# A change to a kernel

A Trainium2 kernel in Tile. Each change is traced through the code before it is run; then its result is given, and at the end why.

## The inputs

From the reference program:

~~~python
D_MODEL = 1024
BATCH = 1
SEQ = 512
DEPTH = 1
N_MEM = 256
GDN_HEADS = 8
GDN_DK = 128
GDN_DV = 128
GDN_KW = GDN_HEADS * GDN_DK
GDN_VW = GDN_HEADS * GDN_DV
SHORT_CONV = 4
CHUNK = 64
CONV_CH = D_MODEL
CONV_WIDTH = 31
XATTN_HEADS = 4
XATTN_HD = D_MODEL // XATTN_HEADS
D_FF = 2816
QKV_W = 2 * GDN_KW + GDN_VW
IN_SIZES = (QKV_W, GDN_VW, GDN_HEADS, GDN_HEADS, 2 * CONV_CH, 2 * D_MODEL)
IN_WIDTH = QKV_W + GDN_VW + 2 * GDN_HEADS + 2 * CONV_CH + 2 * D_MODEL
DN_ALPHA = (2 * DEPTH) ** 0.25
DN_BETA = (8 * DEPTH) ** -0.25
LN_EPS = 1e-5
RMS_EPS = 1e-6
kernel_name = "hybrid_gdn_conformer_deepnorm_block"
_first_inputs = setup_inputs
_narrow_inputs = setup_inputs
~~~

The reference program's inputs, by name, type and shape:

~~~text
x: float32 [1, 512, 1024]
mem: float32 [1, 256, 1024]
ffn1_wg: float32 [1, 1024, 2816]
ffn1_wu: float32 [1, 1024, 2816]
ffn1_wd: float32 [1, 2816, 1024]
ln1_g: float32 [1, 1024]
ln1_b: float32 [1, 1024]
w_in: float32 [1, 1024, 8208]
gdn_conv_qkv: float32 [1, 4, 3072]
gdn_a_log: float32 [1, 8]
gdn_dt_bias: float32 [1, 8]
gdn_norm_g: float32 [1, 128]
w_gdn_out: float32 [1, 1024, 1024]
conv_dw_w: float32 [1, 31, 1024]
conv_dw_b: float32 [1, 1024]
conv_ln_g: float32 [1, 1024]
conv_ln_b: float32 [1, 1024]
w_conv_out: float32 [1, 1024, 1024]
b_conv_out: float32 [1, 1024]
w_mix_out: float32 [1, 1024, 1024]
ln2_g: float32 [1, 1024]
ln2_b: float32 [1, 1024]
w_xq: float32 [1, 1024, 1024]
w_xkv: float32 [1, 1024, 2048]
w_xo: float32 [1, 1024, 1024]
ln3_g: float32 [1, 1024]
ln3_b: float32 [1, 1024]
ffn2_wg: float32 [1, 1024, 2816]
ffn2_wu: float32 [1, 1024, 2816]
ffn2_wd: float32 [1, 2816, 1024]
ln4_g: float32 [1, 1024]
ln4_b: float32 [1, 1024]
~~~

## The kernel

This version passes the check below. Parts that the changes do not touch are left out, as marked.

~~~python
from contextlib import ExitStack, contextmanager
import numpy as np
import concourse.bass as bass
import concourse.tile as tile
from concourse import mybir
F32 = mybir.dt.float32
F32R = mybir.dt.float32r
AF = mybir.ActivationFunctionType
ALU = mybir.AluOpType
AX = mybir.AxisListType
PSUM = bass.MemoryType.PSUM
DRAM = bass.MemoryType.DRAM
P = 128
SEQ = 512
D = 1024
KT = D // P
# ... lines 17 to 22 stand in the diff
CW = 31
PAD = CW - 1
CPAGE = 544
NCHK = SEQ // P
LATE = 20000
PACE = dict(k=(6.6, 1.6, 4.6, 2.8), i=(37.5, 2, 3, 2, 2.3, 2, 2.5), b=(7.8, 1.25), s=(3.2, 2.1, 2.2, 1.8, 2.4, 2.1, 2.2, 1.5, 1.5, 3), q=(8, 5.5), v=(7.2,))
SLIP = 0
PAIRS = (2, 1)
GLU = 8 - sum(PAIRS)
WB = 4
BANKS = dict(prep=2, inv=1, scan=1)
LN_EPS = 1e-5
RMS_EPS = 1e-6
ALPHA = 2.0 ** 0.25
# ... lines 37 to 48 left out
def bc(ap, shape):
    return ap.broadcast_to(shape)
def paced(steps, waits):
    for _, w in zip(steps, waits, strict=True):
        yield w
class Agenda:
    def __init__(self):
        self.now, self.jobs = 0, []
    def start(self, chain):
        self._go([self.now, chain])
    def _go(self, job):
        w = next(job[1], None)
        if w is not None:
            job[0] += w
            self.jobs.append(job)
    def step(self):
        due = [j for j in self.jobs if j[0] <= self.now]
        for j in sorted(due, key=lambda j: j[0]):
            self.jobs.remove(j)
            j[0] = max(j[0], self.now - SLIP)
            self._go(j)
    def finish(self):
        while self.jobs:
# ... lines 72 to 91 stand in the diff
                pl = pool.tile([P, page], F32R, name=f"wl{i}_{j}", tag=tl, bufs=bufs)
            wh, wl = (t[:, j % page:j % page + step] for t in (ph, pl))
            kn.split(wh, wl, w[:, j:j + step])
# ... lines 95 to 122 stand in the diff
    def during(self, t):
        if self.to_x and t >= 2:
            self.to_stream(t - 2)
    def after(self, half, t, ps):
        nc = self.kn.nc
        hs = slice(half * 512, (half + 1) * 512)
        r, st = self.rows[t], self.stats[t]
        nc.vector.scalar_tensor_tensor(r[:, hs], r[:, hs], self.scale, ps, op0=ALU.mult, op1=ALU.add)
        nc.vector.bn_stats(st[:, half], r[:, hs])
# ... lines 132 to 148 stand in the diff
        for hf in range(2):
            tp = kn.gp()
            for c in range(4):
# ... lines 152 to 158 stand in the diff
    def __init__(self, kn, hi, lo):
        self.kn, self.hi, self.lo = kn, hi, lo
    def during(self, t):
        pass
    def after(self, half, t, ps):
# ... lines 164 to 182 stand in the diff
        self.mh = self.par[:, NPAR:NPAR + 8]
    def load_consts(self):
        nc = self.nc
        self.in_order(nc.sync.dma_start(self.con, self.a["con"]))
        self.in_order(nc.sync.dma_start(self.par[:, 0:NPAR], self.a["par"]))
        self.zs = []
        for i in range(4):
            z = self.dr.tile([8 * (16 * SEQ + 16)], F32, name=f"zs{i}")
            self.in_order(nc.sync.dma_start(z, self.a["zero"]))
            self.zs.append(z)
        nc.vector.memset(self.mh, -0.5)
    def in_order(self, ins):
        if self.first_loads:
            self.tc.keep_in_program_order(ins)
    def nm(self, s):
        self.n += 1
        return f"{s}_{self.n}"
    def psum(self, tag):
        return self.ps.tile([P, 512], F32, name=self.nm(tag), tag=tag, bufs=self.banks[tag])
    def acc(self):
        return self.accp.tile([P, 512], F32, name=self.nm("acc"), tag="acc", bufs=4)
    def gp(self):
        return self.psum("gp")
    @contextmanager
    def psum_pool(self, name, **banks):
        with self.tc.tile_pool(name=name, bufs=1, space=PSUM, reuse_waits="tile") as self.ps:
            self.banks = banks
            yield
    @contextmanager
    def pages(self, name):
        with self.tc.tile_pool(name=name, bufs=1, reuse_waits="tile") as big, \
                self.tc.tile_pool(name=name + "s", bufs=1, reuse_waits="tile") as small:
            yield big, small
    def split(self, hi, lo, src):
        self.nc.scalar.copy(hi, src)
        self.nc.vector.tensor_tensor(lo, src, hi.bitcast(F32), op=ALU.subtract)
    def pcol(self, c, n=1):
        return self.par[:, c:c + n]
    def pin(self, ins, cols):
        if self.agenda:
            self.tc.keep_in_program_order(ins)
            self.agenda.now += max(cols, P) / 2400
    def mm(self, out, **kw):
        self.pin(self.nc.tensor.matmul(out, **kw), out.shape[-1] * (1 if kw["lhsT"].dtype == F32R else 4))
    def transpose4(self, out, src):
        for c in range(4):
            s = slice(c * P, (c + 1) * P)
            self.pin(self.nc.tensor.transpose(out[:, s], src[:, s], self.ident), 2 * P)
    def a_steps(self, ps, w, xh, xl, lo, hi, nk=KT):
        for k in range(nk):
            wh, wl = w(k * P, (k + 1) * P)
            self.mm(ps[:, lo:hi], lhsT=wh, rhs=xh(k, lo, hi), start=(k == 0), stop=False)
            self.mm(ps[:, lo:hi], lhsT=wl, rhs=xh(k, lo, hi), start=False, stop=False)
            self.mm(ps[:, lo:hi], lhsT=wh, rhs=xl(k, lo, hi), start=False, stop=(k == nk - 1))
            yield k
    def a_mm(self, ps, w, xh, xl, lo, hi, mid=None):
# ... lines 239 to 248 stand in the diff
        self.a_mm(ps, self.W.next(), xh, xl, 0, n)
        return ps
    def a_four_first(self, between):
        xh, xl = self.x_hi, self.x_lo
        ws = [self.W.next() for _ in range(4)]
        ps = [self.acc() for _ in range(4)]
        for i, (p, w) in enumerate(zip(ps, ws)):
            self.a_mm(p, w, xh, xl, 0, 256, between.get(i))
        for p, w in zip(ps, ws):
            self.a_mm(p, w, xh, xl, 256, 512)
        return ps
    def b_mm(self, ps, w, k2, th, tl, first, last):
        wh, wl = w(k2 * 512, (k2 + 1) * 512)
        mm = self.nc.tensor.matmul
        mm(ps, lhsT=th, rhs=wh, start=first, stop=False)
        mm(ps, lhsT=th, rhs=wl, start=False, stop=False)
        mm(ps, lhsT=tl, rhs=wh, start=False, stop=last)
    def b_form(self, nk, hi, lo, ln, nt=NT, tail=4, ahead=None):
        nch = nk // 2
        if ahead:
            self.W.place(nk, *ahead)
        for half in range(2):
            ps = [(self.acc if half == 0 else self.gp)() for _ in range(nt)]
            if half and ahead:
                self.W.fill(nch + ahead[0])
            nt_out = min(nch, tail if half else 1)
            for ci in range(nch - nt_out):
                w = self.W.next()
                for k2 in range(2):
                    k = 2 * ci + k2
                    for t in range(nt):
                        ts = slice(t * P, (t + 1) * P)
                        self.b_mm(ps[t], w, k2, hi(k)[:, ts], lo(k)[:, ts], k == 0, False)
            ws = [self.W.next() for _ in range(nt_out)]
            for t in range(nt):
                ts = slice(t * P, (t + 1) * P)
                for j, w in enumerate(ws):
                    for k2 in range(2):
                        k = 2 * (nch - nt_out + j) + k2
                        self.b_mm(ps[t], w, k2, hi(k)[:, ts], lo(k)[:, ts], k == 0, k == nk - 1)
# ... lines 289 to 307 stand in the diff
                    g, u = self.first[2 * f:2 * f + 2]
                else:
                    g, u = self.a_tile(), self.a_tile()
                s = pool.tile([P, SEQ], F32, name=self.nm("s"), tag="s", bufs=2)
                nc.scalar.activation(s, g, AF.Silu)
                nc.vector.tensor_tensor(s, s, u, op=ALU.mult)
                h = pool.tile([P, SEQ], F32R, name=self.nm("hh"), tag="hh", bufs=FT)
                l = pool.tile([P, SEQ], F32R, name=self.nm("hl"), tag="hl", bufs=FT)
# ... lines 316 to 324 stand in the diff
                self.first = ln.rest()
    def gating(self, mp, ab):
        nc = self.nc
        absb = mp.tile([16, SEQ], F32, name="absb", tag="ug0", bufs=1)
        nc.scalar.copy(absb, ab[0:16, :])
        tp = self.psum("prep")
        for c in range(NCHK):
            nc.tensor.transpose(tp[:, c * 16:(c + 1) * 16], absb[:, c * P:(c + 1) * P], self.ident[0:16, 0:16])
        tv = tp[:, 0:64].rearrange("p (c n) -> p c n", n=16)
        sh = [P, NCHK, HEADS]
        def new(s):
            return self.small.tile(sh, F32, name=self.nm(s), tag=s, bufs=1)
        av, sp, e, d, s, s2, p = (new(x) for x in ("ga", "gsp", "ge", "gd", "gs", "gs2", "gpl"))
        self.beta, self.eg, self.edec, self.egl, self.g = (new(x) for x in ("beta", "eg", "edec", "egl", "g"))
        V = nc.vector
        V.tensor_tensor(av, tv[:, :, 0:8], bc(self.pcol(C_DTB, 8).unsqueeze(1), sh), op=ALU.add)
        nc.scalar.activation(e, av, AF.Abs)
        nc.scalar.activation(e, e, AF.Exp, scale=-1.0)
        V.tensor_scalar(d, e, 2.0, None, op0=ALU.add)
        V.reciprocal(d, d)
        V.tensor_tensor(s, e, d, op=ALU.mult)
        V.tensor_tensor(s2, s, s, op=ALU.mult)
        V.tensor_scalar(p, s2, 1.0 / 15.0, None, op0=ALU.mult)
        for q in (13, 11, 9, 7, 5, 3):
            V.scalar_tensor_tensor(p, p, 1.0 / q, s2, op0=ALU.add, op1=ALU.mult)
        V.scalar_tensor_tensor(p, p, 1.0, s, op0=ALU.add, op1=ALU.mult)
        V.tensor_scalar(sp, av, 0.0, None, op0=ALU.max)
        V.scalar_tensor_tensor(sp, p, 2.0, sp, op0=ALU.mult, op1=ALU.add)
        ea = self.small.tile([P, HEADS], F32, name="ea", tag="ea", bufs=1)
        nc.scalar.activation(ea, self.pcol(C_ALOG, 8), AF.Exp)
        V.scalar_tensor_tensor(self.g, sp, -1.0, bc(ea.unsqueeze(1), sh), op0=ALU.mult, op1=ALU.mult)
        nc.scalar.activation(e, tv[:, :, 8:16], AF.Exp, scale=-1.0)
        V.tensor_scalar(e, e, 1.0, None, op0=ALU.add)
        V.reciprocal(self.beta, e)
        self.gh, self.gl = (self.small.tile(sh, F32R, name=n, tag=n, bufs=1) for n in ("gh", "gl"))
        self.split(self.gh, self.gl, self.g)
        self.later = mp.tile([P, P], F32R, name="later", tag="later", bufs=1)
        nc.scalar.copy(self.later, self.con[:, K_V:K_V + P])
        gf = self.g.rearrange("p c h -> p (c h)")
        cs = self.psum("prep")
        for j, k in enumerate((K_U, K_V, K_ONE)):
            nc.tensor.matmul(cs[:, j * 32:(j + 1) * 32], lhsT=self.con[:, k:k + P], rhs=gf, start=True, stop=True)
        for j, t in enumerate((self.eg, self.edec, self.egl)):
            nc.scalar.activation(t.rearrange("p c h -> p (c h)"), cs[:, j * 32:(j + 1) * 32], AF.Exp)
    def decay(self, mp, h):
        nc = self.nc
        ps = self.psum("prep")
        for i, (eng, g) in enumerate(((nc.vector, self.gh), (nc.vector, self.gl))):
            ug = mp.tile([P, NCHK, P], F32R, name=self.nm("ug"), tag=f"ug{i}", bufs=1)
            eng.tensor_tensor(ug, bc(self.con[:, K_U:K_U + P].unsqueeze(1), [P, NCHK, P]),
                              bc(g[:, :, h:h + 1].bitcast(F32), [P, NCHK, P]), op=ALU.mult)
# ... lines 376 to 379 left out
        nc.gpsimd.tensor_tensor(d3, d3, bc(self.con[:, K_U:K_U + P].unsqueeze(1), [P, NCHK, P]), op=ALU.mult)
        return dd
    def conv4(self, ps, dst, mt):
        nc = self.nc
        w = lambda j: self.pcol(C_SC + 4 * mt + j)
        nc.scalar.activation(dst, ps, AF.Copy, scale=w(3))
        for j in (2, 1, 0):
            o = 3 - j
            nc.vector.scalar_tensor_tensor(dst[:, o:], ps[:, :SEQ - o], w(j), dst[:, o:], op0=ALU.mult, op1=ALU.add)
        nc.scalar.activation(dst, dst, AF.Silu)
    def pool_pin(self, ins):
        if self.agenda:
            self.tc.keep_in_program_order(ins)
# ... lines 393 to 400 left out
    def scaled(self, hp, tag, bufs, src, s):
        t = hp.tile([P, SEQ], F32, name=self.nm(tag), tag=tag, bufs=bufs)
        for c in range(NCHK):
            self.nc.scalar.activation(t[:, c * P:(c + 1) * P], src[:, c * P:(c + 1) * P], AF.Copy, scale=s[:, c:c + 1])
        return t
    def head_k(self, hp, h, ps, dd, st):
# ... lines 407 to 416 left out
        nc.vector.tensor_scalar(rk, rk, RMS_EPS, None, op0=ALU.add)
        self.rsqrt(rk)
        nc.vector.tensor_tensor(skb, rk, self.beta[:, :, h], op=ALU.mult)
        nc.vector.tensor_tensor(skg, skb, self.eg[:, :, h], op=ALU.mult)
        nc.vector.tensor_tensor(skd, rk, self.edec[:, :, h], op=ALU.mult)
        kb = hp.tile([P, SEQ], F32, name=self.nm("kb"), tag="tmp", bufs=4)
        nc.vector.tensor_tensor(kb.rearrange("p (c d) -> p c d", d=P), tk.rearrange("p (c d) -> p c d", d=P),
                                bc(skb.unsqueeze(2), [P, NCHK, P]), op=ALU.mult)
        ktok = hp.tile([P, SEQ], F32, name=self.nm("ktok"), tag="ktok", bufs=3)
        nc.scalar.copy(ktok, tk)
# ... lines 427 to 430 left out
        kbT = hp.tile([P, SEQ], F32, name=self.nm("kbT"), tag="tmp", bufs=4)
        nc.scalar.copy(kbT, tkb)
        d3 = dd.rearrange("p (c i) -> p c i", i=P)
        self.pool_tt(d3, d3, bc(rk.unsqueeze(2), [P, NCHK, P]), ALU.mult)
# ... lines 435 to 437 left out
        for c in range(NCHK):
            s = slice(c * P, (c + 1) * P)
            self.mm(mps[:, s], lhsT=kT[:, s], rhs=kbT[:, s], start=True, stop=True)
        MT = hp.tile([P, SEQ], F32, name=self.nm("MT"), tag="MT", bufs=3)
        nc.vector.tensor_tensor(MT, mps, dd, op=ALU.mult)
# ... lines 443 to 445 left out
        self.pool_tt(bm.rearrange("p (c i) -> p c i", i=P), MT.rearrange("p (c i) -> p c i", i=P),
                     bc(self.con[:, K_M16:K_M16 + P].unsqueeze(1), [P, NCHK, P]), ALU.mult)
        st["bm"] = bm
    def invert_blocks(self, hp, st):
# ... lines 450 to 452 left out
        X = hp.tile([n, B, B], F32, name=self.nm("xb"), tag="xb", bufs=2)
        tmp = hp.tile([n, 64], F32, name=self.nm("xt"), tag="xt", bufs=2)
# ... lines 455 to 472 left out
        for src, tag in ((X, "X"), (XT, "Y")):
# ... lines 474 to 479 left out
    def invert_rest(self, hp, st):
        nc = self.nc
        mm = self.mm
        yield
        X, MT = st["X"], st["MT"]
        Y = st["Y"]
# ... lines 486 to 488 left out
        t1 = self.psum("inv")
        for s in cs:
            mm(t1[:, s], lhsT=bm[:, s], rhs=X[:, s], start=True, stop=True)
        t1s = hp.tile([P, SEQ], F32, name=self.nm("t1"), tag="t1", bufs=2)
# ... lines 493 to 497 left out
        nc.vector.tensor_tensor(X, X, z, op=ALU.subtract)
        nc.vector.transpose(Y, X)
        yield
        G = 32
        g = lambda x, c: x[:, c * G:(c + 1) * G]
        t1 = self.psum("inv")
        t1s = hp.tile([P, SEQ], F32, name=self.nm("t1"), tag="t1", bufs=2)
        lows = [(slice(b, b + G), slice(b + G, b + 2 * G)) for b in (0, 2 * G)]
        for up, lo in lows:
# ... lines 507 to 514 left out
        up, lo = lows[0]
# ... lines 516 to 525 left out
        t1 = self.psum("inv")
# ... lines 527 to 529 left out
        t1s = hp.tile([P, SEQ], F32, name=self.nm("t1"), tag="t1", bufs=2)
# ... lines 531 to 543 left out
        nc.scalar.activation(nwT, nw, AF.Copy, scale=-1.0)
# ... lines 545 to 575 left out
    def scan(self, mp, hp, h, st, ozs):
        nc = self.nc
        mm = self.mm
# ... lines 579 to 637 left out
    def conv_norm(self, mp, cs, t):
        nc = self.nc
        ts = slice(t * P, (t + 1) * P)
        zn = [mp.tile([P, 512], F32, name=self.nm("zn"), tag="a31", bufs=2) for _ in range(2)]
        st = self.small.tile([P, 2, 6], F32, name=self.nm("st"), tag="st", bufs=2)
        mv = self.small.tile([P, 4], F32, name=self.nm("mv"), tag="mv", bufs=2)
        tps = []
        for hf in range(2):
            tp = self.psum("prep")
# ... lines 647 to 653 left out
        for hf in range(2):
# ... lines 655 to 657 left out
        for hf in range(2):
            tp = self.psum(("inv", "scan")[hf])
# ... lines 660 to 665 left out
    def mixers(self, res, dst):
        nc, tc = self.nc, self.tc
        S = 512
        with self.pages("mix") as (mp, self.small), ExitStack() as ctx:
            ctx.enter_context(self.psum_pool("psm", **BANKS))
            self.small.tile([P, 8], F32, name="pad")
# ... lines 672 to 688 left out
            with self.pages("heads") as (hp, self.small2):
                bufs = dict(kT=2, qT=3, ktok=3, MT=3, AT=3, vb=3, X=3, Y=3, tmp=4, z=3, bm=2, t1=2)
                def page(tag, dt=F32):
# ... lines 692 to 696 left out
                def pages(srcs):
                    hi, lo = [], []
                    for s, th, tl in zip(srcs, hi_tags, lo_tags):
                        hi.append(page(th, F32R))
                        lo.append(page(tl, F32R))
                        self.split(hi[-1], lo[-1], s)
                    return hi, lo
# ... lines 704 to 731 left out
                for p in range(HEADS + 2):
# ... lines 733 to 736 left out
                    for _ in range(PAIRS[p] if p < len(PAIRS) else 0):
                        lin = []
                        jobs[1:1] = [lin.append, lambda ps, lin=lin: glu(lin[0], ps)]
                    if p >= 2:
                        jobs.insert(0, lambda ps, p=p: self.head_z(hp, p - 2, ps, sts[p - 2]))
                    for done in jobs:
                        for _ in tile_job(done):
                            agenda.step()
                agenda.finish()
                self.agenda = None
                oh, ol = pages(ozs)
                for t in range(NT):
                    for _ in self.conv_norm(mp, cs, t):
                        for m in (2 * t, 2 * t + 1):
                            ya = self.a_tile(lambda k, a, b: oh[k][:, a:b], lambda k, a, b: ol[k][:, a:b])
                            nc.vector.tensor_tensor(yp[m], yp[m], ya, op=ALU.mult)
                sgc = [gate(t) for t in late]
                ch, cl = pages([c[:, 0:S] for c in cs])
                yh, yl = [], []
                for m in range(8):
                    yc = self.a_tile(lambda k, a, b: ch[k][:, a:b], lambda k, a, b: cl[k][:, a:b])
                    nc.vector.scalar_tensor_tensor(sgc[m], yc, self.pcol(C_BCO + m), sgc[m], op0=ALU.add, op1=ALU.mult)
                    nc.vector.tensor_tensor(yp[m], yp[m], sgc[m], op=ALU.add)
                    h = mp.tile([P, S], F32R, name=self.nm("yh"), tag="dd", bufs=9)
                    l = mp.tile([P, S], F32R, name=self.nm("yl"), tag="c", bufs=8)
                    self.split(h, l, yp[m])
                    yh.append(h)
                    yl.append(l)
            ctx.close()
            with self.psum_pool("psl", gp=4), self.pages("ln2") as (lp, small):
                ln = LayerNorm(self, lp, small, 2, res, ALPHA, LN_EPS, dst, True)
                self.b_form(KT, lambda k: yh[k], lambda k: yl[k], ln)
                self.first = ln.rest()
    def xattn(self, res, dst):
        nc, tc = self.nc, self.tc
        N = NMEM
        with self.psum_pool("psx", gp=4), self.pages("xat") as (xp, small):
            qh, ql = [], []
            def qsplit(ps):
                h = xp.tile([P, SEQ], F32R, name=self.nm("qh"), tag="qh", bufs=8)
                l = xp.tile([P, SEQ], F32R, name=self.nm("ql"), tag="ql", bufs=8)
                self.split(h, l, ps)
                qh.append(h)
                ql.append(l)
            for ps in self.first:
                qsplit(ps)
            for m in range(4, KT):
                qsplit(self.a_tile())
            mh, ml = [], []
            for i in range(4):
# ... lines 787 to 790 left out
                self.split(h, l, ms)
                mh.append(h)
                ml.append(l)
            mhk = lambda k: mh[k // 2][:, (k % 2) * N:(k % 2 + 1) * N]
            mlk = lambda k: ml[k // 2][:, (k % 2) * N:(k % 2 + 1) * N]
            kh = xp.tile([P, KT, N], F32R, name="kh")
            kl = xp.tile([P, KT, N], F32R, name="kl")
            for m in range(KT):
                ps = self.a_tile(lambda k, a, b: mhk(k), lambda k, a, b: mlk(k), N)
                self.split(kh[:, m], kl[:, m], ps[:, 0:N])
            vh = xp.tile([P, 2, D], F32R, name="vh")
            vl = xp.tile([P, 2, D], F32R, name="vl")
            mm = nc.tensor.matmul
            pes, oh, ol = {}, [], []
            def scores(hd):
                pes[hd] = []
                for t in range(NT):
                    ts = slice(t * P, (t + 1) * P)
                    sp = self.acc()
                    for kk in range(2):
                        k = 2 * hd + kk
                        mm(sp[:, 0:N], lhsT=qh[k][:, ts], rhs=kh[:, k], start=(kk == 0), stop=False)
                        mm(sp[:, 0:N], lhsT=qh[k][:, ts], rhs=kl[:, k], start=False, stop=False)
                        mm(sp[:, 0:N], lhsT=ql[k][:, ts], rhs=kh[:, k], start=False, stop=(kk == 1))
                    sm = small.tile([P, 4], F32, name=self.nm("sm"), tag="sm", bufs=8)
                    nc.vector.tensor_reduce(sm[:, 0:1], sp[:, 0:N], axis=AX.X, op=ALU.max)
                    nc.vector.tensor_scalar(sm[:, 1:2], sm[:, 0:1], -1.0 / 16.0, None, op0=ALU.mult)
                    pe = xp.tile([P, N], F32, name=self.nm("pe"), tag="pe", bufs=12)
                    nc.scalar.activation(pe, sp[:, 0:N], AF.Exp, bias=sm[:, 1:2], scale=1.0 / 16.0, accum_out=sm[:, 2:3])
                    nc.vector.reciprocal(sm[:, 3:4], sm[:, 2:3])
                    nc.vector.tensor_scalar(pe, pe, sm[:, 3:4], None, op0=ALU.mult)
                    pes[hd].append(pe)
            def transposed(hd):
                out = []
                pT = [self.gp(), self.gp()]
                for t, pe in enumerate(pes[hd]):
                    for mt in range(2):
                        nc.tensor.transpose(pT[mt][:, t * P:(t + 1) * P], pe[:, mt * P:(mt + 1) * P], self.ident)
                for mt in range(2):
                    h = xp.tile([P, SEQ], F32R, name=self.nm("pth"), tag="mmh", bufs=4)
                    l = xp.tile([P, SEQ], F32R, name=self.nm("ptl"), tag="mml", bufs=4)
                    self.split(h, l, pT[mt])
                    out.append((h, l))
                return out
            def values(hd, pt):
                for f in range(2):
                    fs = slice(hd * 256 + f * P, hd * 256 + (f + 1) * P)
                    op = self.acc()
                    for mt in range(2):
                        h, l = pt[mt]
                        mm(op, lhsT=vh[:, mt, fs], rhs=h, start=(mt == 0), stop=False)
                        mm(op, lhsT=vl[:, mt, fs], rhs=h, start=False, stop=False)
                        mm(op, lhsT=vh[:, mt, fs], rhs=l, start=False, stop=(mt == 1))
                    h = xp.tile([P, SEQ], F32R, name=self.nm("aoh"), tag="qh", bufs=8)
                    l = xp.tile([P, SEQ], F32R, name=self.nm("aol"), tag="ql", bufs=8)
                    self.split(h, l, op)
                    oh.append(h)
                    ol.append(l)
            scores(0)
            self.b_form(KT, mhk, mlk, Keep(self, vh, vl), nt=2, tail=1)
            pts = {}
            for hd in range(1, XH + 2):
                if hd < XH:
                    scores(hd)
                if hd <= XH:
                    pts[hd - 1] = transposed(hd - 1)
                if hd >= 2:
                    values(hd - 2, pts[hd - 2])
            ln = LayerNorm(self, xp, small, 3, res, ALPHA, LN_EPS, dst, True)
            self.b_form(KT, lambda k: oh[k], lambda k: ol[k], ln, ahead=(2, xp, "mmh", "mml", 4))
            self.first = ln.rest()
    def run(self):
# ... lines 863 to 869 stand in the diff
def a_chunks(w):
    k, n = w.shape
    return [np.ascontiguousarray(w[:, m * P:(m + 1) * P].reshape(KT, P, P).transpose(1, 0, 2)).reshape(P, 1024)
            for m in range(n // P)]
def b_chunks(w):
# ... lines 875 to 880 stand in the diff
    con = np.zeros((P, NCON), np.float32)
    i = np.arange(P)
    k, n = i[:, None], i[None, :]
    con[:, K_ID:K_ID + P] = k == n
    con[:, K_U:K_U + P] = k <= n
    con[:, K_V:K_V + P] = k > n
    con[:, K_ONE:K_ONE + P] = 1.0
    con[:, K_M16:K_M16 + P] = (k // 32 == n // 32) & (k // 16 % 2 == 0) & (n // 16 % 2 == 1)
    return con
# ... lines 890 to 902 stand in the diff
    tq, tz, tl, tg, tga, tgc = (a_chunks(m) for m in (qkv, z, lin, gate, ga, gc))
    tab = a_chunks(np.pad(ab, ((0, 0), (0, P - 16))))
    for m in range(GLU):
        if m == 2:
            chunks.extend(tab)
        chunks.extend((tl[m], tg[m]))
    for p in range(HEADS + 2):
        part = [tq[8 + p], tq[p], tq[16 + p]] if p < HEADS else tga[4 * (p - HEADS):4 * (p - HEADS) + 4]
        m = GLU + sum(PAIRS[:p + 1])
        for i in range(PAIRS[p] if p < len(PAIRS) else 0):
            part[1:1] = [tl[m - 1 - i], tg[m - 1 - i]]
        if p >= 2:
            part.insert(0, tz[p - 2])
        chunks.extend(part)
    chunks.extend(a_chunks(w["w_gdn_out"]))
    chunks.extend(tgc)
    chunks.extend(a_chunks(w["w_conv_out"]))
    chunks.extend(b_chunks(w["w_mix_out"]))
    chunks.extend(a_chunks(w["w_xq"]))
    chunks.extend(a_chunks(w["w_xkv"][:, 0:D]))
    chunks.extend(b_chunks(w["w_xkv"][:, D:2 * D]))
    chunks.extend(b_chunks(w["w_xo"]))
    ffn(2)
    par = np.zeros((P, NPAR), np.float32)
    par[:, C_SC:C_SC + 96] = w["gdn_conv_qkv"].reshape(4, 24, P).transpose(2, 1, 0).reshape(P, 96)
    par[:, C_DW:C_DW + 8 * CW] = w["conv_dw_w"].reshape(CW, 8, P).transpose(2, 1, 0).reshape(P, 8 * CW)
# ... lines 929 to 931 left out
    par[:, C_CLB:C_CLB + 8] = tiles_of(w["conv_ln_b"], 8)
    par[:, C_GNG] = w["gdn_norm_g"]
    par[:, C_ALOG:C_ALOG + 8] = w["gdn_a_log"]
    par[:, C_DTB:C_DTB + 8] = w["gdn_dt_bias"]
    x, mem = w["x"][0], w["mem"][0]
    out = {
        "wall": np.stack(chunks),
        "x": np.ascontiguousarray(x),
        "xT": np.ascontiguousarray(x.T.reshape(KT, P, SEQ)),
        "memT": np.ascontiguousarray(mem.T.reshape(4, 2, P, NMEM).transpose(0, 2, 1, 3)).reshape(4, P, 512),
        "con": constants(),
        "par": par,
        "zero": np.zeros(8 * (16 * SEQ + 16), np.float32),
# ... lines 945 to 959 stand in the diff
~~~

## The check

Each version is built for the chip and then run in the instruction-level simulator with its race detector on. The run must end, and the outputs must be finite and agree with the reference within bounds. A version can fail by a data race, a semaphore race, a deadlock, NaN or inf, wrong values, a read of memory that it has not written, or a refusal by the build. The simulator fills memory that was never written with NaN and refuses most reads of bytes that still belong to an earlier tile. Tile gives a tile its slot at its first write; tiles of one tag take their slots in the order in which the code first writes them, while other ready work may be reordered; a deadlock over slots is found when the kernel is built.

## Change 1, to the kernel above

~~~diff
--- before.py
+++ after.py
@@ -17,6 +17,7 @@
 NT = SEQ // P
 DFF = 2816
 FT = DFF // P
+TH = SEQ // 2
 NMEM = 256
 HEADS = 8
 XH = 4
@@ -72,20 +73,20 @@
             self.now = max(self.now, min(j[0] for j in self.jobs))
             self.step()
 class Weights:
-    def __init__(self, kn, n, depth):
-        self.kn, self.n, self.depth = kn, n, depth
+    def __init__(self, kn, seq, depth):
+        self.kn, self.seq, self.n, self.depth = kn, seq, len(seq), depth
         self.made, self.pos, self.tiles, self.places = 0, 0, {}, {}
+        self.limit = self.n
     def _make(self):
         kn, i = self.kn, self.made
         nc = kn.nc
         w = kn.wp.tile([P, 1024], F32, name=f"w{i}", tag="w", bufs=3)
-        pool, th, tl, bufs = self.places.pop(i, (kn.wp, "wh", "wl", WB))
-        step = 1024 if pool is kn.wp and i else 512
+        pool, th, tl, bufs, page = self.places.pop(i, (kn.wp, "wh", "wl", WB, 1024))
+        step = page if i else 512
         for j in range(0, 1024, 1024 if i else 512):
             s = slice(j, j + (1024 if i else 512))
-            kn.in_order(nc.sync.dma_start(w[:, s], kn.a["wall"][i, :, s]))
+            kn.in_order(nc.sync.dma_start(w[:, s], kn.a["wall"][self.seq[i], :, s]))
         parts = []
-        page = 1024 if pool is kn.wp else 512
         for j in range(0, 1024, step):
             if j % page == 0:
                 ph = pool.tile([P, page], F32R, name=f"wh{i}_{j}", tag=th, bufs=bufs)
@@ -95,28 +96,65 @@
             parts.append((wh, wl))
         self.tiles[i] = lambda s, e: tuple(t[:, s % step:(e - 1) % step + 1] for t in parts[s // step])
         self.made += 1
-    def place(self, first, n, pool, th, tl, bufs):
+    def place(self, first, n, pool, th, tl, bufs, page=512):
         for i in range(self.pos + first, self.pos + first + n):
             assert i >= self.made
-            self.places[i] = (pool, th, tl, bufs)
+            self.places[i] = (pool, th, tl, bufs, page)
     def fill(self, n):
-        while self.made < min(self.n, self.pos + n):
+        while self.made < min(self.limit, self.pos + n):
             self._make()
     def next(self):
         self.fill(1 + self.depth)
         t = self.tiles.pop(self.pos)
         self.pos += 1
         return t
+class Quads:
+    TAGS = dict(a="wa", b="wb", c="w", d="wd", s="w")
+    def __init__(self, kn, pool, base, lead):
+        self.kn, self.pool, self.base, self.lead = kn, pool, base, lead
+        self.blocks = {}
+    def block(self, j, name):
+        if (j, name) not in self.blocks:
+            kn, tag = self.kn, self.TAGS[name]
+            pool, bufs = (kn.wp, 3) if tag == "w" else (self.pool, 2)
+            t = pool.tile([P, 1024], F32, name=kn.nm("w" + name), tag=tag, bufs=bufs)
+            if name != "s":
+                kn.in_order(kn.nc.sync.dma_start(t, kn.a["wall"][self.base + 4 * j + "abcd".index(name)]))
+            self.blocks[j, name] = t
+        return self.blocks[j, name]
+    def load(self, j, names):
+        for n in names:
+            self.block(j, n)
+    def sums(self, j):
+        g = self.kn.nc.gpsimd
+        a, c, d, s = (self.block(j, n) for n in "acds")
+        g.tensor_tensor(s, c, d, op=ALU.add)
+        g.tensor_tensor(c, a, c, op=ALU.subtract)
+        g.tensor_tensor(a, s, a, op=ALU.subtract)
+    def last_sum(self, j):
+        a, b = self.block(j, "a"), self.block(j, "b")
+        self.kn.nc.gpsimd.tensor_tensor(b, b, a, op=ALU.subtract)
+    def operand(self, j, p):
+        kn = self.kn
+        if p in "12" and j < self.lead:
+            return kn.W.next()
+        src = self.block(j, {"1": "a", "2": "b", "6": "a", "7": "c", "5": "s", "3": "b", "4": "d"}[p])
+        h = kn.wp.tile([P, 1024], F32R, name=kn.nm("qh"), tag="wh", bufs=WB)
+        l = kn.wp.tile([P, 1024], F32R, name=kn.nm("ql"), tag="wl", bufs=WB)
+        kn.split(h, l, src)
+        return lambda s, e: (h[:, s:e], l[:, s:e])
 class LayerNorm:
-    def __init__(self, kn, pool, small, i, res, scale, eps, dst, to_x):
+    def __init__(self, kn, pool, small, i, res, scale, eps, dst, to_x, tags=("lngb", 2, "row")):
         self.kn, self.pool, self.small, self.eps, self.dst, self.to_x = kn, pool, small, eps, dst, to_x
         self.scale = scale
         nc = kn.nc
-        self.gb = pool.tile([P, 2 * D], F32, name=kn.nm("lngb"), tag="lngb", bufs=1)
-        nc.sync.dma_start(self.gb, kn.a[f"ln{i}"])
+        gtag, gbufs, rtag = tags
+        self.g, self.b = (pool.tile([P, D], F32, name=kn.nm("lngb"), tag=gtag, bufs=gbufs) for _ in range(2))
+        nc.sync.dma_start(self.g, kn.a[f"ln{i}"][:, 0:D])
+        nc.sync.dma_start(self.b, kn.a[f"ln{i}"][:, D:2 * D])
         self.rows, self.stats = [], []
         for t in range(NT):
-            r = pool.tile([P, D], F32, name=kn.nm("row"), tag="row", bufs=NT)
+            r = pool.tile([P, D], F32, name=kn.nm("row"), tag=rtag, bufs=NT)
             nc.sync.dma_start(r, res[t * P:(t + 1) * P, :])
             self.rows.append(r)
             self.stats.append(small.tile([P, 2, 6], F32, name=kn.nm("st"), tag="st", bufs=NT))
@@ -132,17 +170,16 @@
         if half:
             self.normalise(t)
     def normalise(self, t):
-        nc, r, gb = self.kn.nc, self.rows[t], self.gb
+        nc, r = self.kn.nc, self.rows[t]
         mv = self.small.tile([P, 4], F32, name=self.kn.nm("mv"), tag="mv", bufs=NT)
         nc.vector.bn_aggr(mv[:, 0:2], self.stats[t])
         nc.vector.tensor_scalar(mv[:, 2:3], mv[:, 1:2], self.eps, None, op0=ALU.add)
         nc.gpsimd.tensor_tensor(mv[:, 3:4], mv[:, 2:3], self.kn.mh[:, 0:1], op=ALU.pow)
         hs = [slice(0, 512), slice(512, D)]
         for s in hs:
-            nc.vector.scalar_tensor_tensor(r[:, s], r[:, s], mv[:, 0:1], gb[:, s], op0=ALU.subtract, op1=ALU.mult)
-        for i, s in enumerate(hs):
-            nc.vector.scalar_tensor_tensor(r[:, s], r[:, s], mv[:, 3:4], gb[:, D + 512 * i:D + 512 * (i + 1)],
-                                           op0=ALU.mult, op1=ALU.add)
+            nc.vector.scalar_tensor_tensor(r[:, s], r[:, s], mv[:, 0:1], self.g[:, s], op0=ALU.subtract, op1=ALU.mult)
+        for s in hs:
+            nc.vector.scalar_tensor_tensor(r[:, s], r[:, s], mv[:, 3:4], self.b[:, s], op0=ALU.mult, op1=ALU.add)
             nc.sync.dma_start(self.dst[t * P:(t + 1) * P, s], r[:, s])
     def to_stream(self, t):
         kn, r = self.kn, self.rows[t]
@@ -152,7 +189,8 @@
                 k = 4 * hf + c
                 kn.nc.tensor.transpose(tp[:, c * P:(c + 1) * P], r[:, k * P:(k + 1) * P], kn.ident)
             ks = slice(4 * hf, 4 * hf + 4)
-            kn.split(kn.xh[:, t, ks, :], kn.xl[:, t, ks, :], tp.rearrange("p (k t) -> p k t", t=P))
+            ts = slice(t % 2 * P, (t % 2 + 1) * P)
+            kn.split(kn.xh[:, t // 2, ks, ts], kn.xl[:, t // 2, ks, ts], tp.rearrange("p (k t) -> p k t", t=P))
     def rest(self):
         return self.kn.a_four_first({2: lambda: self.to_stream(2), 3: lambda: self.to_stream(3)})
 class Keep:
@@ -164,19 +202,19 @@
         s = slice(half * 512, (half + 1) * 512)
         self.kn.split(self.hi[:, t, s], self.lo[:, t, s], ps)
 class Kern:
-    def __init__(self, nc, tc, ctx, a, nchunks):
-        self.nc, self.tc, self.a = nc, tc, a
+    def __init__(self, nc, tc, ctx, a, seq, quads):
+        self.nc, self.tc, self.a, self.quads = nc, tc, a, quads
         lead = ctx.enter_context(tc.tile_pool(name="lead", bufs=1))
         lead.tile([P, 480], F32, name="lead")
         self.wp = ctx.enter_context(tc.tile_pool(name="wp", bufs=1))
         self.cp = ctx.enter_context(tc.tile_pool(name="cp", bufs=1))
         self.accp = ctx.enter_context(tc.tile_pool(name="accp", bufs=1, space=PSUM))
         self.dr = ctx.enter_context(tc.tile_pool(name="dr", bufs=1, space=DRAM))
-        self.W = Weights(self, nchunks, 2)
+        self.W = Weights(self, seq, 2)
         self.n, self.agenda, self.first_loads = 0, None, False
         cp = self.cp
-        self.xh = cp.tile([P, NT, KT, P], F32R, name="xh")
-        self.xl = cp.tile([P, NT, KT, P], F32R, name="xl")
+        self.xh = cp.tile([P, 2, KT, TH], F32R, name="xh")
+        self.xl = cp.tile([P, 2, KT, TH], F32R, name="xl")
         self.con = cp.tile([P, NCON], F32, name="con")
         self.par = cp.tile([P, 512], F32, name="par")
         self.ident = self.con[:, K_ID:K_ID + P]
@@ -239,10 +277,12 @@
         for k in self.a_steps(ps, w, xh, xl, lo, hi):
             if mid and k == KT // 2:
                 mid()
+    def x_part(self, x, k, lo, hi):
+        return x[:, :, k, :] if hi - lo == SEQ else x[:, lo // TH, k, lo % TH:(hi - 1) % TH + 1]
     def x_hi(self, k, lo, hi):
-        return self.xh[:, lo // P:hi // P, k, :]
+        return self.x_part(self.xh, k, lo, hi)
     def x_lo(self, k, lo, hi):
-        return self.xl[:, lo // P:hi // P, k, :]
+        return self.x_part(self.xl, k, lo, hi)
     def a_tile(self, xh=None, xl=None, n=SEQ):
         xh, xl = xh or self.x_hi, xl or self.x_lo
         ps = self.acc()
@@ -289,19 +329,186 @@
                     if half and j == nt_out // 2:
                         ln.during(t)
                 ln.after(half, t, ps[t])
+    def product(self, bank, w, xh, xl, first):
+        for g in range(2):
+            o = bank[:, g * TH:(g + 1) * TH]
+            for k in range(4):
+                wh, wl = w((4 * g + k) * P, (4 * g + k + 1) * P)
+                for n, (a, b) in enumerate(((wh, xh(k)), (wl, xh(k)), (wh, xl(k)))):
+                    self.tc.keep_in_program_order(self.nc.tensor.matmul(
+                        o, lhsT=a, rhs=b, start=(first and g == k == n == 0), stop=False, skip_group_check=True))
+    def stream_blocks(self, pool):
+        nc = self.nc
+        xh, xl = self.xh, self.xl
+        f = {}
+        def load(n, k0, t0, steps=1):
+            f[n] = pool.tile([P, 4, TH], F32, name=f"x{n}", tag="h", bufs=FT // 2)
+            q = 4 // steps
+            for i in range(0, 4, q):
+                self.in_order(nc.sync.dma_start(
+                    f[n][:, i:i + q], self.a["xT"][k0 + i:k0 + i + q, :, t0:t0 + TH].rearrange("k p t -> p k t")))
+        def raw(n, hf, k0, steps=1):
+            q = 4 // steps
+            for i in range(0, 4, q):
+                self.split(xh[:, hf, k0 + i:k0 + i + q], xl[:, hf, k0 + i:k0 + i + q], f[n][:, i:i + q])
+            return lambda k: xh[:, hf, k0 + k], lambda k: xl[:, hf, k0 + k]
+        def two_parts(t):
+            h = pool.tile([P, 4, TH], F32R, name=self.nm("th"), tag="th", bufs=4)
+            l = pool.tile([P, 4, TH], F32R, name=self.nm("tl"), tag="tl", bufs=4)
+            self.split(h, l, t)
+            return lambda k: h[:, k], lambda k: l[:, k]
+        x = {}
+        load("a", 0, 0, 2)
+        self.W.fill(1)
+        x["1"] = raw("a", 0, 0, 2)
+        load("c", 4, 0)
+        self.W.fill(2)
+        x["2"] = raw("c", 0, 4)
+        load("b", 0, TH)
+        load("d", 4, TH)
+        self.W.fill(4)
+        def combine():
+            V, G = nc.vector, nc.gpsimd
+            t1, t2 = (pool.tile([P, 4, TH], F32, name=self.nm("xt"), tag="h", bufs=FT // 2) for _ in range(2))
+            V.tensor_tensor(t1, f["b"], f["a"], op=ALU.subtract)
+            V.tensor_tensor(t2, f["d"], t1, op=ALU.subtract)
+            x["6"] = two_parts(t2)
+            G.tensor_tensor(f["b"], f["d"], f["b"], op=ALU.subtract)
+            x["7"] = two_parts(f["b"])
+            x["5"] = two_parts(t1)
+            x["3"] = raw("d", 1, 4)
+            G.tensor_tensor(f["c"], f["c"], t2, op=ALU.subtract)
+            x["4"] = two_parts(f["c"])
+        return x, combine
+    def gate_up(self, i, pool, x, combine):
+        nc = self.nc
+        n = FT // 2
+        lead = 2
+        order = [(0, "1"), (0, "2"), (1, "1"), (1, "2"), (0, "6"), (0, "7"), (0, "5"), (1, "6"), (0, "3"), (1, "7"),
+                 (0, "4"), (1, "5"), (2, "1"), (1, "3"), (2, "2"), (1, "4")]
+        for j in range(2, n - 2):
+            order += [(j, "6"), (j, "7"), (j, "5"), (j + 1, "1"), (j, "3"), (j + 1, "2"), (j, "4")]
+        j = n - 2
+        order += [(j, "6"), (j, "7"), (j, "5"), (j + 1, "1"), (j, "3"), (j + 1, "2"), (j + 1, "6"), (j + 1, "7"),
+                  (j + 1, "5"), (j, "4"), (j + 1, "3"), (j + 1, "4")]
+        assert len(order) == len(set(order)) == 7 * n
+        at = {jp: s for s, jp in enumerate(order)}
+        q = Quads(self, pool, self.quads[i], lead)
+        self.W.limit = self.W.pos + 2 * lead
+        ops, hs, X, Y, Z, sv = {}, [], {}, {}, {}, {}
+        def tmp(tag):
+            return pool.tile([P, SEQ], F32, name=self.nm(tag), tag=tag, bufs=2)
+        def add_product(t, o):
+            nc.scalar.activation(t[:, 0:TH], t[:, 0:TH], AF.Silu)
+            nc.vector.tensor_tensor(o, t[:, 0:TH], t[:, TH:SEQ], op=ALU.mult)
+        def ahead(s):
+            for d, what in ((9, "load"), (6, "sums"), (2, "split")):
+                if not s + d < len(order) or s + d < 0:
+                    continue
+                j, p = order[s + d]
+                if what == "load":
+                    if p == "6":
+                        q.load(j, "cd")
+                        if j < lead:
+                            q.load(j, "ab")
+                    elif p in "12" and j >= lead:
+                        q.load(j, "ab"["12".index(p)])
+                elif what == "sums":
+                    if p == "6" and j < lead:
+                        q.sums(j)
+                    elif p == "3":
+                        q.last_sum(j)
+                elif (j, p) not in ops:
+                    ops[j, p] = q.operand(j, p)
+                    if p == "1" and j >= lead:
+                        q.sums(j)
+        for s in range(-9, 0):
+            if s == -4:
+                combine()
+            ahead(s)
+        for s, (j, p) in enumerate(order):
+            ahead(s)
+            if p == "1":
+                X[j] = self.acc()
+            elif p == "2":
+                Y[j] = self.gp()
+            elif p == "7":
+                Z[j] = self.gp()
+            self.product({"1": X, "6": X, "5": X, "3": X, "2": Y, "7": Z, "4": Z}[p][j], ops.pop((j, p)), *x[p],
+                         first=(p in "127"))
+            if p == "1":
+                hs.append(pool.tile([P, 2, SEQ], F32, name=self.nm("h"), tag="h", bufs=FT // 2))
+                sv[j, "p"] = tmp("sp")
+                nc.scalar.copy(sv[j, "p"], X[j])
+            elif p == "2":
+                t = sv[j, "p"]
+                nc.vector.tensor_tensor(t, Y[j], t, op=ALU.add)
+                add_product(t, hs[j][:, 0, 0:TH])
+            elif p == "6":
+                sv[j, "u"] = tmp("su")
+                nc.scalar.copy(sv[j, "u"], X[j])
+            elif p == "5":
+                t = tmp("sw")
+                nc.scalar.copy(t, X[j])
+                nc.vector.tensor_tensor(t, Z[j], t, op=ALU.add)
+                add_product(t, hs[j][:, 1, TH:SEQ])
+            elif p == "3":
+                t = pool.tile([P, TH], F32, name=self.nm("s"), tag="s", bufs=2)
+                nc.scalar.activation(t, X[j][:, 0:TH], AF.Silu)
+                nc.vector.tensor_tensor(hs[j][:, 0, TH:SEQ], t, X[j][:, TH:SEQ], op=ALU.mult)
+            elif p == "4":
+                t = sv[j, "u"]
+                nc.vector.tensor_tensor(t, Z[j], t, op=ALU.add)
+                add_product(t, hs[j][:, 1, 0:TH])
+            if self.first_loads and s == 8:
+                self.load_consts()
+                self.first_loads = False
+        self.W.limit = self.W.n
+        return hs
+    def down(self, pool, hs, ln, tail, ahead):
+        if ahead:
+            self.W.place(FT, *ahead)
+        ps = [(self.acc(), self.gp()) for _ in range(NT)]
+        parts = {}
+        def part(k):
+            if k < FT and k not in parts:
+                t = pool.tile([P, 2, SEQ], F32R, name=self.nm("hs"), tag=("wa", "wb", "wd")[k % 3], bufs=2)
+                self.split(t[:, 0], t[:, 1], hs[k // 2][:, k % 2])
+                parts[k] = t
+        def mm(t, half, k, w):
+            ts = slice(t * P, (t + 1) * P)
+            self.b_mm(ps[t][half], w, half, parts[k][:, 0, ts], parts[k][:, 1, ts], k == 0, k == FT - 1)
+        for k in range(FT - tail):
+            for i in range(3):
+                part(k + i)
+            w = self.W.next()
+            for t in range(NT):
+                for half in range(2):
+                    mm(t, half, k, w)
+        for k in range(FT - tail, FT):
+            part(k)
+        if ahead:
+            self.W.fill(tail + ahead[0])
+        ws = [self.W.next() for _ in range(tail)]
+        for t in range(NT):
+            for half in range(2):
+                for j, w in enumerate(ws):
+                    mm(t, half, FT - tail + j, w)
+                if half == 0:
+                    ln.during(t)
+                ln.after(half, t, ps[t][half])
+    def ffn_seven(self, i, res, dst):
+        with self.psum_pool(f"psf{i}", gp=4), self.pages(f"ffn{i}") as (pool, small):
+            self.first_loads = True
+            x, combine = self.stream_blocks(pool)
+            hs = self.gate_up(i, pool, x, combine)
+            ln = LayerNorm(self, pool, small, 1 if i == 1 else 4, res, 2 * ALPHA, 4 * LN_EPS, dst, True,
+                           tags=("tl", 4, "th"))
+            self.down(pool, hs, ln, 4, (4, pool, "h", "h", FT // 2, 1024))
+            self.first = ln.rest()
     def ffn(self, i, first, res, dst, to_x):
         nc, tc = self.nc, self.tc
         with self.psum_pool(f"psf{i}", gp=4), self.pages(f"ffn{i}") as (pool, small):
-            if first:
-                self.first_loads = True
-                for k in range(KT):
-                    if k % 2 == 0:
-                        xs2 = pool.tile([P, D], F32, name=self.nm("xs"), tag="row", bufs=NT)
-                    xs = xs2[:, (k % 2) * SEQ:(k % 2 + 1) * SEQ]
-                    self.in_order(nc.sync.dma_start(xs, self.a["xT"][k]))
-                    if k == 0:
-                        self.W.fill(1)
-                    self.split(self.x_hi(k, 0, SEQ), self.x_lo(k, 0, SEQ), xs.rearrange("p (t c) -> p t c", c=P))
             hh, hl = [], []
             for f in range(FT):
                 if f < 2 and not first:
@@ -316,9 +523,6 @@
                 self.split(h, l, s)
                 hh.append(h)
                 hl.append(l)
-                if f == 2 and first:
-                    self.load_consts()
-                    self.first_loads = False
             ln = LayerNorm(self, pool, small, 1 if i == 1 else 4, res, 2 * ALPHA, 4 * LN_EPS, dst, to_x)
             self.b_form(FT, lambda k: hh[k], lambda k: hl[k], ln, ahead=(4, pool, "hh", "hl", FT) if to_x else None)
             if to_x:
@@ -863,7 +1067,7 @@
         nc = self.nc
         self.zi = 0
         rd = [self.dr.tile([SEQ, D], F32, name=f"res{i}") for i in range(3)]
-        self.ffn(1, True, self.a["x"], rd[0], True)
+        self.ffn_seven(1, self.a["x"], rd[0])
         self.mixers(rd[0], rd[1])
         self.xattn(rd[1], rd[2])
         self.ffn(2, False, rd[2], self.a["out"], False)
@@ -875,6 +1079,16 @@
     k, n = w.shape
     return [np.ascontiguousarray(w[2 * i * P:2 * (i + 1) * P, h * 512:(h + 1) * 512].reshape(2, P, 512).transpose(1, 0, 2)).reshape(P, 1024)
             for h in range(n // 512) for i in range(k // (2 * P))]
+def d_chunks(w):
+    return [np.ascontiguousarray(w[k * P:(k + 1) * P]) for k in range(FT)]
+def quad_chunks(a, b):
+    out = []
+    for j in range(FT // 2):
+        for f, h in ((0, 0), (0, 1), (1, 0), (1, 1)):
+            c = slice((2 * j + f) * P, (2 * j + f + 1) * P)
+            out.append(np.concatenate([m[h * 512:(h + 1) * 512, c].reshape(4, P, P).transpose(1, 0, 2).reshape(P, 512)
+                                       for m in (a, b)], axis=1))
+    return out
 def tiles_of(v, n):
     return np.asarray(v).reshape(n, P).T
 def constants():
@@ -890,13 +1104,16 @@
 def lay_out(inp):
     g = {k: np.asarray(v) for k, v in inp.items()}
     w = {k: (v if k in ("x", "mem") else v[0]) for k, v in g.items()}
-    chunks = []
+    chunks = quad_chunks(w["ffn1_wg"], w["ffn1_wu"])
+    quads = {1: 0}
+    seq = [0, 1, 4, 5]
+    ahead = len(chunks)
     def ffn(n):
         a, b = a_chunks(w[f"ffn{n}_wg"]), a_chunks(w[f"ffn{n}_wu"])
         for p in zip(a, b):
             chunks.extend(p)
         chunks.extend(b_chunks(w[f"ffn{n}_wd"]))
-    ffn(1)
+    chunks.extend(d_chunks(w["ffn1_wd"]))
     win = w["w_in"]
     qkv, z, ab = win[:, 0:3072], win[:, 3072:4096], win[:, 4096:4112]
     lin, gate, ga, gc = (win[:, 4112 + i * 1024:4112 + (i + 1) * 1024] for i in range(4))
@@ -945,15 +1162,15 @@
     }
     for i in range(1, 5):
         out[f"ln{i}"] = np.ascontiguousarray(np.broadcast_to(np.concatenate([w[f"ln{i}_g"], w[f"ln{i}_b"]]), (P, 2 * D)))
-    return out
+    return out, seq + list(range(ahead, len(chunks))), quads
 def kernel(**inputs):
     import concourse.bacc as bacc
     from concourse.bass_utils import run_bass_kernel_spmd
-    arrays = lay_out(inputs)
+    arrays, seq, quads = lay_out(inputs)
     nc = bacc.Bacc("TRN2", target_bir_lowering=False, num_devices=1)
     a = {n: nc.dram_tensor(n, v.shape, mybir.dt.from_np(v.dtype), kind="ExternalInput").ap() for n, v in arrays.items()}
     a["out"] = nc.dram_tensor("out", (SEQ, D), F32, kind="ExternalOutput").ap()
     with tile.TileContext(nc) as tc, ExitStack() as ctx:
-        Kern(nc, tc, ctx, a, arrays["wall"].shape[0]).run()
+        Kern(nc, tc, ctx, a, seq, quads).run()
     r = run_bass_kernel_spmd(nc, [arrays], core_ids=[0])
     return r.results[0]["out"].reshape(1, SEQ, D)
~~~

### Trace

1. Hunks, in order.
- `TH = 256`. `Weights` takes `seq`, gains `limit` and a `page` per place.
- `Quads`: tags wa, wb, wd (2 slots each), staging tag "w" (3), "wh"/"wl" (4).
- `LayerNorm`: gamma and beta as two tiles, tags passed in. `to_stream` and `x_part` use xh/xl `[P, 2, KT, TH]`.
- `product`, `stream_blocks`, `gate_up`, `down`, `ffn_seven`: acc and gp banks, tags h (11), th, tl, sp, su, sw, s.
- `ffn` loses its first-load branch; the host gains `quad_chunks`, `d_chunks`, `seq`, `quads`.

2. Is the algebra right? Blocks a, b, c, d are (f,h) = (0,0), (0,1), (1,0), (1,1), so the matrix is [a b; c d]; x is [xa xb; xc xd]. `sums` gives s=c+d, c:=a-c, a:=s-a; `last_sum` gives b:=b-(s-a). `combine` gives t1=xb-xa, t2=xd-t1, f["b"]=xd-xb, f["c"]=xc-t2.
- X collects P1, +P6, +P5, +P3, which is C12.
- Y+P1 is C11. Z after "7" plus X after "5" is C22.
- Z after "4" plus the saved X after "6" is P1+P6+P7 + d(xc-t2), which is C21; the sign fits.
The four stores cover `hs[j]` rows 0 and 1, both token halves. The algebra closes.

3. PSUM bits. `start=(first and g == k == n == 0)` starts once per bank, though each bank holds two 256-column groups. Does columns 256–511 add stale data? The Trainium skill's PSUM page says the start clears the bits of the whole 2 KiB bank and that a matmul without it overwrites where the bit is clear. The g=1 matmuls therefore overwrite at k=0, n=0 and add afterwards. "6", "5" and "3" on X and "4" on Z never start, so they add to the kept sums. Matmuls are pinned in program order. The reads between them (`nc.scalar.copy(sv[j, "p"], X[j])`) are tracked accesses of that bank, so the next product waits. Closed.

4. Order list. Indices: 0 (0,1), 1 (0,2), 2 (1,1), 3 (1,2), 4 (0,6), 5 (0,7), 6 (0,5), 7 (1,6), 8 (0,3), 9 (1,7), 10 (0,4), 11 (1,5), 12 (2,1), 13 (1,3), 14 (2,2), 15 (1,4); seven per j=2..8 give 16..64; the tail twelve are 65..76. Total 77 = 7·11, so the assert holds. "7" precedes "5" and "5" precedes "4" for every j, the tail included (72, 73, 76 for j=10).

5. Are in-place sums timed after the raw splits? For j=2, split of "1" is at s=10 and `sums(2)` follows it in that call; split of "2" is at s=12 and `last_sum` at s=14. For j=10: splits at 66 and 68, `sums` at 66, `last_sum` at 69. For j<2, "1" and "2" come from `W`, with `seq` 0, 1, 4, 5, which are a0, b0, a1, b1. Right values.

6. Slot deadlock in tag "w" (3 slots): first writes run w0..w3, c0, c1, s0, s1, c2, s2, ... s1 is written at s=1 with c0, c1 and s0 live; it needs c0, freed by the split of (0,7), coded at s=3. Is there a cycle? That split needs `sums(0)`, earlier on GpSimd, and the "wh" slot of w1, freed by product 1. Neither depends on s1, whose value is first needed at index 7. Later: c2 takes a slot freed by index 6 or 9, s3 (s=17) follows c2's split (s=15), s10 (s=66) follows c9's (s=64). No cycle.

7. Pinned loads while `first_loads` is true. An operand split for index i reuses the "wh" slot of index i-4.
- a2 at s=3 needs a0: split 4 (product 0) and `last_sum(0)`.
- b2 at s=5 needs split 8, which needs product 4; product 4 is coded before it.
- d2 at s=7 needs split 10, which needs product 6, also before it.
Even if pinned DMAs and matmuls form one sequence, each load waits only on earlier products. After s=8 loads are unpinned: d10 at s=62 precedes d8's split in the same call, and that split needs only product 60. Closed.

8. Other tags. "h": four x blocks, t1, t2, hs0..4 fill 11 slots; hs5 onward reuse x slots whose readers lie in `combine`. th and tl hold x6, x7, x5, x4 until the last products; rows and gamma/beta then take them. su: su10 (71) follows su8's end (64). acc and gp never hold more than four live tiles: around index 14, Z0 is gone and Z1, Y2 remain.

9. `down`. pos=4 at entry, so `place(22, 4, ...)` covers 26..29 against made=4; the assert holds. `W.limit` is restored. Parts cycle three tags by two slots; part 21 reuses wa after part 15. All 22 parts are split before `W.fill(8)` at pos 22, so placed weights on "h" wait only for earlier splits. Chunks 22..25 need four "wh" slots, which exist. With page 1024, `t[:, s % step:(e - 1) % step + 1]` gives 512:1024 for half 1; with 512 it gives 0:512.
`during(2)` takes gp banks of ps[0][1] and ps[1][1], already read by `after`. `rest` reads half 0 after streams 0 and 1, and half 1 after 2 and 3.

10. First writers. xh half 1, k 0..3 is unwritten in ffn1; x1, x2 and x3 read other quarters, and `to_stream` fills it all before `rest`. `mh` and `ident` arrive at s=8, well before the first LayerNorm. `d_chunks` rows match `b_mm`'s half index; `wall` continues at 44, which is `ahead`.

11. Legality and space. GpSimd touches only SBUF. Each VectorE operation has at most one PSUM input, which the Trainium skill requires. Pool bytes per partition: 44+16+16+24+12+2 = 114 KiB, against 116 KiB for the old tags 88+4+8+16. Unseen lines may call `x_hi` with other ranges; full width and ranges within a half are served.

12. Weighing: no fault was met. The riskiest access is the b2/d2 reload while pinned; it is closed by the four-deep "wh" rotation, whose needed product is always the preceding one. Residual doubt lies in rounding of the seven-product form and in pinning details. The forecast is a pass.

Verdict before the run: it passes the check (chance of passing: 83 in 100).

### Result

The version passed the check. It also gave the right result on a Trainium2 chip.

## Why change 1 passed

A near version deadlocked:

~~~text
DeadlockException: Deadlock detected!
Tile w2_160 (needed by I-161, InstDMACopy from kernel.py::87) is waiting for a slot of tag 'w' of pool 'wp' (bufs=3); all of that tag's slots are held by wc_15_148, wc_1_116, ws_19_156.
Tile lngb_300_2700 (needed by I-2702, InstDMACopy from kernel.py::152) is waiting for a slot of tag 'tl' of pool 'ffn1' (bufs=4); all of that tag's slots are held by tl_10_134, tl_12_138, tl_14_145, tl_8_129.
Tile row_302_2704 (needed by I-2705, InstDMACopy from kernel.py::157) is waiting for a slot of tag 'th' of pool 'ffn1' (bufs=4); all of that tag's slots are held by th_11_137, th_13_144, th_7_128, th_9_133.
[cut]
~~~

From that version to this one:

~~~diff
--- before.py
+++ after.py
@@ -77,4 +77,5 @@
         self.kn, self.seq, self.n, self.depth = kn, seq, len(seq), depth
         self.made, self.pos, self.tiles, self.places = 0, 0, {}, {}
+        self.limit = self.n
     def _make(self):
         kn, i = self.kn, self.made
@@ -101,5 +102,5 @@
             self.places[i] = (pool, th, tl, bufs, page)
     def fill(self, n):
-        while self.made < min(self.n, self.pos + n):
+        while self.made < min(self.limit, self.pos + n):
             self._make()
     def next(self):
@@ -366,4 +367,5 @@
         load("b", 0, TH)
         load("d", 4, TH)
+        self.W.fill(4)
         def combine():
             V, G = nc.vector, nc.gpsimd
@@ -393,4 +395,5 @@
         at = {jp: s for s, jp in enumerate(order)}
         q = Quads(self, pool, self.quads[i], lead)
+        self.W.limit = self.W.pos + 2 * lead
         ops, hs, X, Y, Z, sv = {}, [], {}, {}, {}, {}
         def tmp(tag):
@@ -412,5 +415,5 @@
                         q.load(j, "ab"["12".index(p)])
                 elif what == "sums":
-                    if p == "6":
+                    if p == "6" and j < lead:
                         q.sums(j)
                     elif p == "3":
@@ -418,4 +421,6 @@
                 elif (j, p) not in ops:
                     ops[j, p] = q.operand(j, p)
+                    if p == "1" and j >= lead:
+                        q.sums(j)
         for s in range(-9, 0):
             if s == -4:
@@ -459,4 +464,5 @@
                 self.load_consts()
                 self.first_loads = False
+        self.W.limit = self.W.n
         return hs
     def down(self, pool, hs, ln, tail, ahead):
~~~

Three-slot tag "w" could most easily have broken. `self.W.fill(4)` in `stream_blocks` makes w0 to w3 before any `Quads` block, and `self.W.limit = self.W.pos + 2 * lead` keeps `next` from making w4 during `gate_up`.

The near version lacks both, so only w0 and w1 exist when the look-ahead begins. It codes c0 (`wc_1_116`), c1 (`wc_15_148`) and s0 (`ws_19_156`); then the first `kn.W.next()` asks for w2. The message shows exactly these three holders and `w2_160` waiting.

By the code, c0 is freed by the split for (0, "7"), s0 by (0, "5"), c1 by (1, "7"). Each split writes "wh" tiles coded after w2's own "wh" tile, which needs w2: a cycle. The rule, stated under "The check", is that tiles of one tag are first written in code order. The waits of `lngb` and `row` on "tl" and "th" likely follow, since those slots stay held until the last products.

`fill(4)` alone would likely not do (not run): at s=0 `next`, at position 2, would fill to five, putting w4 behind c0, c1 and s0 in the same cycle.

The trace in hindsight. The forecast was right. Step 6 decided it: its order "w0..w3, c0, c1, s0, s1, c2, s2" is the one that avoids the near version's cycle. It never names `self.W.fill(4)` as its cause, and step 9 mentions the limit only as restored.

Step 12, "whose needed product is always the preceding one", is false: step 7's a2, at s=3, needs product 0, while product 2 precedes it; d10 at s=62 needs 60, not 61. Its choice of riskiest access also missed tag "w".

Step 8, "whose readers lie in `combine`", is false: the raw splits of "a" and "c" run earlier in `stream_blocks`; only the last readers lie there.

Step 10, "`to_stream` fills it all before `rest`", is false: `to_stream(2)` and `to_stream(3)`, which write half 1, run inside `rest`, in the first loop of `a_four_first`; its second loop then reads that half, as step 9 says.

The result settles the doubts over pinning and rounding. The unseen `x_hi` ranges of step 11 caused no failure.

To carry over. When a prefetching loader and a look-ahead share one slot tag, write out that tag's first writes in code order, and check that no request waits on a tile whose release needs a second shared tag's slot coded after that request's own.
